# A change to a kernel

A Trainium2 kernel in raw Bass. Each change is traced through the code before it is run; then its result is given, and at the end why.

## The inputs

From the reference program:

~~~python
D_MODEL = 1024
BATCH = 1
SEQ = 256
DEPTH = 2
N_MEM = 256
HEAD_DIM = 64
ROPE_THETA = 500000.0
ROPE_FRACTION = 4
RMS_EPS = 1e-6
NEG_INF = -1e30
TINY = 1e-20
DSA_HEADS = 8
DSA_IDX_HEADS = 8
DSA_IDX_DIM = 32
DSA_TOPK = 256
DSA_QBLOCK = 128
MOBA_HEADS = 8
MOBA_BLOCK = 256
MOBA_TOPK = 3
MOBA_QBLOCK = 32
NSA_HEADS = 16
NSA_GROUPS = 4
NSA_CMP_LEN = 32
NSA_CMP_STRIDE = 16
NSA_SEL_LEN = 64
NSA_SEL_TOPK = 16
NSA_WINDOW = 512
NSA_QBLOCK = 32
NSA_FORCE = 1e4
MEM_HEADS = 4
MEM_HEAD_DIM = 128
D_FF = ((8 * D_MODEL + 3 * 256 - 1) // (3 * 256)) * 256
AB_SIZES = (DSA_HEADS * HEAD_DIM, HEAD_DIM, HEAD_DIM, DSA_IDX_HEADS * DSA_IDX_DIM, DSA_IDX_DIM, DSA_IDX_HEADS, MOBA_HEADS * HEAD_DIM, MOBA_HEADS * HEAD_DIM, MOBA_HEADS * HEAD_DIM)
AB_WIDTH = sum(AB_SIZES)
AB_MIX_WIDTH = (DSA_HEADS + MOBA_HEADS) * HEAD_DIM
C_SIZES = (NSA_HEADS * HEAD_DIM,) + (NSA_GROUPS * HEAD_DIM,) * 6 + (NSA_HEADS * 3,)
C_WIDTH = sum(C_SIZES)
C_MIX_WIDTH = NSA_HEADS * HEAD_DIM
def setup_inputs(seed=0):
    out = dict(first_inputs(seed))
    for name, value in second_inputs(seed + 1).items():
        if name != "x":
            out[name + "_2"] = value
    return out
def setup_inputs(seed=0):
    import zlib
    import numpy as np
    out = dict(_drawn_inputs(seed))
    spreads = {}
    factors = {'norm_mem': 8.0,
     'norm_mem_src': 7.384,
     'dsa_q_norm': 8.0,
     'dsa_k_norm': 8.0,
     'moba_q_norm': 8.0,
     'moba_k_norm': 8.0,
     'nsa_q_norm': 8.0,
     'nsa_kcmp_norm': 8.0,
     'nsa_ksel_norm': 8.0,
     'nsa_kwin_norm': 8.0,
     'nsa_cmp_pos_k': 7.731,
     'mem_q_norm': 8.0,
     'mem_k_norm': 8.0,
     'gm_ln_b_2': 20.39,
     'mla_q_norm_g_2': 8.0,
     'mla_kv_norm_g_2': 4.918,
     'hg_norm_g_2': 23.431,
     'ffn_norm_g_2': 3.654,
     'gm_ln_g_2': 8.0,
     'gm_b_s_2': 2.682,
     'ff_conv_b_2': 8.0}
    for name, (base, spread) in spreads.items():
        noise = np.random.default_rng([zlib.crc32(name.encode()), seed]).standard_normal(out[name].shape)
        drawn = base * np.exp(spread * noise) if base else spread * noise
        out[name] = jnp.asarray(drawn.astype(out[name].dtype))
    for name, factor in factors.items():
        out[name] = (out[name] * factor).astype(out[name].dtype)
    return out
~~~

## The kernel

This version passes the check below. Parts that the changes do not touch are left out, as marked.

~~~python
from contextlib import ExitStack
import numpy as np
import concourse.bass as bass
from concourse import mybir
F32 = mybir.dt.float32
I32 = mybir.dt.int32
ALU = mybir.AluOpType
ACT = mybir.ActivationFunctionType
AX_X = mybir.AxisListType.X
P = 128
TOK = 256
TT = TOK // P
D = 1024
DK = D // P
HD = 64
# ... lines 16 to 19 left out
AB_HEADS = 8
IDX_HEADS, IDX_DIM = 8, 32
NSA_HEADS, NSA_GROUPS = 16, 4
CMP_LEN, CMP_STRIDE = 32, 16
N_CMP = (TOK - CMP_LEN) // CMP_STRIDE + 1
# ... lines 25 to 37 left out
HALVES = (slice(0, P), slice(P, TOK))
# ... lines 39 to 68 left out
    for lin in plan:
        lin.tile0, lin.g0 = tile, group
        tile += lin.K * lin.N
        n = {"F": lin.N, "T": 2 * -(-lin.N // 4)}[lin.kind]
        lin.groups = n
# ... lines 74 to 81 left out
PLAN, FREER, TILES = make_plan()
# ... lines 83 to 88 left out
    at, out = 0, {}
# ... lines 90 to 99 left out
NORM_AB = (2 * AB_HEADS + AB_HEADS + 1) * HD
NORM_NSA = (NSA_HEADS + 2 * NSA_GROUPS) * HD
ROWS, NROWS = offsets([("ab", NORM_AB), ("nsa", NORM_NSA), ("kcmp", HD), ("memq0", MEM_DIM), ("memk0", MEM_DIM),
                       ("memq1", MEM_DIM), ("memk1", MEM_DIM), ("mla", MLA_QR + MLA_KVR)])
CONST, NCONST = offsets([("ident", P), ("ones", P), ("freq", 44), ("causal", TT * TOK), ("cmpmask", TT * 16),
# ... lines 105 to 112 stand in the diff
def build(nc, stream, adaw_d, crow_d, xin, memin, cols_d, rows_d, gmrows_d, gmws_d, cmpw_d, consts_d, pos_d, out_d):
    with ExitStack() as ctx:
# ... lines 115 to 121 left out
        rowt = sb("rowt", [P, NORM_AB])
# ... lines 123 to 130 left out
        stat = sb("stat", [P, 7, 56])
# ... lines 132 to 134 left out
        pair56 = ctx.enter_context(nc.psum_tensor("pair56", [P, 2, 512], F32))
        bank7 = ctx.enter_context(nc.psum_tensor("bank7", [P, 512], F32))
        banks = [pair01[:, 0, :], pair01[:, 1, :], *singles, pair56[:, 0, :], pair56[:, 1, :], bank7]
        spair = (pair56, pair01)
        SUMB, SB, TB = 4, (5, 6), (7, 3)
# ... lines 140 to 142 left out
        def sem(name):
            if name not in sems:
                sems[name] = ctx.enter_context(nc.semaphore(name))
            return sems[name]
        def view(at, *shape):
            n = int(np.prod(shape))
            v = arena[:, at:at + n]
            names = "abcde"[:len(shape)]
            if len(shape) > 1:
                v = v.rearrange(f"p ({' '.join(names)}) -> p {' '.join(names)}", **dict(zip(names[:-1], shape)))
            return v
        def col(name, i=0, n=1):
            at = COLS[name][0] + i
            return cols[:, at:at + n]
# ... lines 157 to 159 left out
        ident, ones = const("ident"), const("ones")
# ... lines 161 to 164 left out
        tm = view(TM, TT, 2688)
        qT, qrT, kT, kwT = view(QT, 8, TOK), view(QRT, 8, TOK), view(KT, 8, TOK), view(KWT, 4, TOK)
        oT = view(OT, 8, TOK)
        pb = view(PB, 3, 2, TOK)
        pT = view(PT, 2, 4, P)
        rtmp = view(QT, 4, TT, 44)
# ... lines 171 to 177 stand in the diff
        h1 = view(HID + 4224, 2, NSA_GROUPS, N_CMP)
        kcmp_tm = view(HID + 4352, 2, HD)
        kcmpT = view(HID + 4480, NSA_GROUPS * N_CMP)
        vcmp = view(HID + 4544, NSA_GROUPS, HD)
        blk = view(PB, 2, 2, CMP_LEN, N_CMP)
# ... lines 183 to 198 left out
        HGB = (5, 6, 7, 4)
        hg_lb = view(2048 * 8 + 3584, 8, DK)
        hg_o, hg_o2 = view(2048 * 2, TT, 1024), view(2048 * 3, TT, 1024)
        HG_OB, HG_TB = (3, 2, 5, 6), (7, 4)
# ... lines 203 to 264 left out
        def pair_jobs(c0, n, dst, d0):
            out = []
            for i in range(0, n, 2):
                m = min(2, n - i)
                out.append(dict(srcs=[tm[:, t, c0 + P * (i + j):c0 + P * (i + j + 1)] for j in range(m)
                                      for t in range(TT)], dst=dst[:, d0 + i:d0 + i + m, :]))
            return out
        turn_sets, n_turn = {}, [0]
        def add_turns(name, jobs):
            turn_sets[name] = (n_turn[0], jobs)
            n_turn[0] += len(jobs)
        dupk = view(HID + 1600, TT, 2 * HD)
        dupi = view(HID + 1856, TT, 4 * IDX_DIM)
        dupn = view(OT, TT, 8, 2 * HD)
        dupr = view(HID + 768, TT, 2 * HD)
# ... lines 280 to 294 stand in the diff
        add_turns("mla_a", pair_jobs(0, 2, view(HID, 3, TOK), 0) + [dict(srcs=[tm[:, t, 256:384] for t in range(TT)],
                                                                         dst=view(HID, 3, TOK)[:, 2:3, :])])
        add_turns("mla_kr", [dict(srcs=[dupr[:, t, :] for t in range(TT)], dst=krT.unsqueeze(1))])
        add_turns("mla_qr", pair_jobs(512, 4, qrT, 0))
# ... lines 299 to 329 left out
        def _(pool):
            def rows(n, name, at):
                o, w = ROWS[name]
                pool.dma_start(rowt[:, at:at + w], rows_d[:, o:o + w]).then_inc(sem("rows_in"), 16)
# ... lines 334 to 346 left out
            pool.wait_ge(sem("rows_in"), 16)
            pool.wait_ge(sem("rows_used0"), 1)
            rows(2, "memk0", rows(1, "memq0", 0))
            pool.wait_ge(sem("rows_in"), 48)
            pool.wait_ge(sem("rows_used1"), 1)
            rows(4, "kcmp", rows(3, "nsa", 0))
            pool.wait_ge(sem("rows_in"), 80)
            ada_tiles(0, ADA_T // 2 + ADA_RING)
            pool.wait_ge(sem("hid_free"), 1)
            pool.dma_start(view(HID, 2 * CMP_LEN * HD + 2 * HD), cmpw_d).then_inc(sem("cmpw_in"), 16)
            pool.wait_ge(sem("cmpw_in"), 16)
            pool.wait_ge(sem("rows_used2"), 1)
            rows(6, "memk1", rows(5, "memq1", 0))
            pool.wait_ge(sem("rows_in"), 112)
            pool.wait_ge(sem("rows_used3"), 1)
            rows(7, "mla", 0)
            pool.wait_ge(sem("rows_in"), 128)
# ... lines 364 to 372 left out
        def _(pe):
            seen, released = [0], [0]
            def mm(out, lhsT, rhs, start, stop):
                return nc.tensor.matmul(out, lhsT, rhs, start=start, stop=stop)
# ... lines 377 to 462 left out
            def h_ready(norm, kind="F"):
                base = H_DONE[norm]
                def ready(n, k, i):
                    if kind == "T":
                        n, i = 0, n
                        late = i == 0 and k == 2
                    else:
                        late = i == 0 and n == 1 and k == 2
                    if late and norm not in ("mem0", "mem1"):
                        norm_sum(norm, 1)
                    if n == 0 and i < TT:
                        pe.wait_ge(sem("h_done"), base + DK * i + k + 1)
                return ready
# ... lines 476 to 485 left out
            def turns(name, ready=None, value=1):
                first, jobs = turn_sets[name]
                if ready is not None:
                    pe.wait_ge(sem(ready), value)
                for j, job in enumerate(jobs, first):
                    if j >= 2:
                        pe.wait_ge(sem("turn_copied"), j - 1)
                    for b, src in enumerate(job["srcs"]):
                        last = nc.tensor.transpose(banks[TB[j % 2]][:, b * P:b * P + P], src, ident)
                    last.then_inc(sem("turned"), 1)
# ... lines 496 to 541 left out
            def ffn(i, norm):
                linear(f"up{i}", lambda k: h[:, k, :], h_ready(f"ffn{i}"), head=HEAD)
                linear(f"down{i}", lambda k: hid[:, k, :],
                       lambda n, k, i2: n == 0 and pe.wait_ge(sem("freed_dve"), FREER[PLAN[f"up{i}"].g0 + FT + k][1]),
                       norm=norm)
            def memory(i, norm):
# ... lines 548 to 552 left out
                pe.wait_ge(sem("turn_copied"), turn_sets[f"memq{i}"][0] + 2)
                lin = PLAN[f"memv{i}"]
                pe.wait_ge(sem("freed_dve"), FREER[lin.g0 + lin.groups - 1][1])
                attention(*(U_MEM0, U_MEM1)[i])
                pe.wait_ge(sem("o_read"), (U_MEM0, U_MEM1)[i][1])
                linear(f"memo{i}", lambda k: oT[:, k, :], norm=norm)
            def body():
# ... lines 560 to 613 stand in the diff
                for kind in range(3):
                    attention(*U_NSA[kind])
                pe.wait_ge(sem("o_read"), U_NSA[2][1])
                linear("nsa_out", lambda k: oT[:, k, :], norm="mem1")
                memory(1, "ffn1")
                ffn(1, "mix2_0")
                for i in range(LAYERS2):
                    hin = (lambda k: h[:, k, :])
                    if i % 3 == 0:
# ... lines 623 to 625 left out
                        for f in range(GM_INNER // P):
# ... lines 627 to 629 left out
                            for c in range(TT):
                                last = mm(banks[SB[j % 2]][:, c * P:c * P + P], gm_v[:, c, f * P:f * P + P],
                                          gm_ws[:, f // 2, :], True, True)
                            last.then_inc(sem("gm_mix"), 1)
# ... lines 634 to 637 left out
                    elif i % 3 == 1:
# ... lines 639 to 641 left out
                        pe.wait_ge(sem("turn_copied"), turn_sets["mla_a"][0] + 2)
# ... lines 643 to 647 left out
                        pe.wait_ge(sem("turn_copied"), turn_sets["mla_qr"][0] + 2)
                        g = PLAN["mla_v"].g0 + PLAN["mla_v"].groups - 1
                        pe.wait_ge(sem("freed_dve"), FREER[g][1])
                        pe.wait_ge(sem("freed_act"), FREER[PLAN["mla_kn"].g0 + MLA_HEADS - 1][1])
# ... lines 652 to 654 left out
                    else:
                        linear("hg_f", hin, h_ready(f"mix2_{i}"), head=HEAD)
                        linear("hg_q", hin)
                        def level(lv):
                            pe.wait_ge(sem("hg_QK"), lv + 1)
                            n = hg_first[lv]
                            Q, K = (hg_Qs[lv % 2], hg_Ks[lv % 2]) if lv < 8 else (hg_q, hg_k)
# ... lines 662 to 741 left out
        def _(act):
            seq = [0]
            def link(ins):
                seq[0] += 1
                ins.then_inc(sem("act_chain"), 1)
                act.wait_ge(sem("act_chain"), seq[0])
# ... lines 748 to 766 left out
                    act.wait_ge(sem("freed_dve"), FREER[lin.g0 + k][1])
# ... lines 768 to 774 left out
                            act.wait_ge(sem("freed_dve"), FREER[lin.g0 + k][1])
# ... lines 776 to 782 left out
            def turn_copies(name):
                first, jobs = turn_sets[name]
                for j, job in enumerate(jobs, first):
                    act.wait_ge(sem("turned"), j + 1)
                    n = len(job["srcs"])
                    nc.scalar.copy(job["dst"], banks[TB[j % 2]][:, 0:n * P].rearrange("p (a t) -> p a t", t=TOK)
                                   ).then_inc(sem("turn_copied"), 1)
# ... lines 790 to 817 left out
            def roots(before, value, src, n, scale, after):
                act.wait_ge(sem(before), value)
                nc.scalar.activation(src, src, ACT.Sqrt, bias=EPS_COL[0:n], scale=scale).then_inc(sem(after), 1)
# ... lines 821 to 826 left out
            def conv(i):
# ... lines 828 to 839 left out
                def gate(t):
                    act.wait_ge(sem("freed_dve"), FREER[lin.g0 + t][1])
# ... lines 842 to 856 left out
            def body():
# ... lines 858 to 863 left out
                act.wait_ge(sem("angles_done"), 1)
# ... lines 865 to 895 stand in the diff
                squares("mem1")
# ... lines 897 to 899 left out
                for i in range(LAYERS2):
                    if i % 3 == 0:
                        lin = PLAN[f"gm_v{i}"]
                        for q in range(8):
                            act.wait_ge(sem("freed_dve"), FREER[lin.g0 + q][1])
# ... lines 905 to 972 left out
        def _(dve):
            seq = [0]
            def link(ins):
                seq[0] += 1
                ins.then_inc(sem("dve_chain"), 1)
                dve.wait_ge(sem("dve_chain"), seq[0])
# ... lines 979 to 1009 left out
                    add(n, slice(0, TOK)).then_inc(sem("freed_dve"), 1)
# ... lines 1011 to 1023 left out
                            add(n, HALVES[1]).then_inc(sem("freed_dve"), 1)
# ... lines 1025 to 1033 left out
                        V.tensor_copy(dst(n % 2, n // 2 * 512, w), banks[g % 2][:, 0:w]).then_inc(sem("freed_dve"), 1)
                    else:
                        V.tensor_copy(dst(n), banks[g % 2][:, 0:TOK]).then_inc(sem("freed_dve"), 1)
# ... lines 1037 to 1040 left out
                dve.wait_ge(sem("freed_dve"), FREER[lin.g0 + lin.groups - 1][1])
# ... lines 1042 to 1053 left out
            def rotate(src, heads, dim, rot, f0, tmp):
                half = rot // 2
                for t in range(TT):
                    v = src[:, t, :].rearrange("p (h d) -> p h d", d=dim)
                    a, b = v[:, :, 0:half], v[:, :, half:rot]
                    c = rope[:, 0, t, f0:f0 + half].unsqueeze(1).broadcast_to([P, heads, half])
                    s = rope[:, 1, t, f0:f0 + half].unsqueeze(1).broadcast_to([P, heads, half])
                    n = heads * half
                    w = [tmp[:, i * n:(i + 1) * n].rearrange("p (h d) -> p h d", d=half) for i in range(4)]
                    V.tensor_tensor(w[0], a, c, ALU.mult)
                    V.tensor_tensor(w[1], b, s, ALU.mult)
                    V.tensor_tensor(w[2], b, c, ALU.mult)
                    link(V.tensor_tensor(w[3], a, s, ALU.mult))
                    V.tensor_tensor(a, w[0], w[1], ALU.subtract)
                    link(V.tensor_tensor(b, w[2], w[3], ALU.add))
# ... lines 1069 to 1125 left out
                    ins.then_inc(sem("freed_dve"), 1)
# ... lines 1127 to 1137 left out
                                           y[:, 2:TOK], ALU.mult, ALU.add).then_inc(sem("freed_dve"), 1)
                    if t >= FT:
                        dve.wait_ge(sem("freed_dve"), FREER[g][1])
# ... lines 1141 to 1168 left out
            def memory(i):
# ... lines 1170 to 1176 left out
                    dve.wait_ge(sem("freed_dve"), FREER[lin.g0 + lin.groups - 1][1])
# ... lines 1178 to 1189 left out
                dve.wait_ge(sem("rows_in"), 16 * (3 if i == 0 else 7))
# ... lines 1191 to 1194 left out
                V.engine_nop().then_inc(sem("rows_used1" if i == 0 else "rows_used3"), 1)
# ... lines 1196 to 1198 left out
            def body():
                link(V.memset(stat[:, :, :], 0.0))
                V.memset(stat[:, 0, 0:1], EPS).then_inc(sem("eps_done"), 1)
# ... lines 1202 to 1215 left out
                for w, quarter in ((0, 0.25), (1, 0.0)):
                    dst = rtmp[:, w, :, :]
# ... lines 1218 to 1230 left out
                def mem_source(i):
                    for k in range(DK):
# ... lines 1233 to 1241 stand in the diff
                    V.reciprocal(rstd[:, 1, :], rstd[:, 0, :]).then_inc(sem("rstd_read"), 1)
                    dve.wait_ge(sem("rstd_read"), n)
                    for k in range(DK):
# ... lines 1245 to 1301 stand in the diff
                        return
                    for qt in range(TT):
                        ins = V.max(out=top8[:, qt, :], in_=score[:, qt, :])
# ... lines 1305 to 1313 left out
                residual("ab_out", "mem0", col("norm_mem0", 0, DK))
                memory(0)
                mem_source(1)
# ... lines 1317 to 1397 stand in the diff
                memory(1)
                V.engine_nop().then_inc(sem("gm_free"), 1)
# ... lines 1400 to 1406 left out
                for i in range(LAYERS2):
                    gate, gain = fin[:, 0, 0:DK], fin[:, 1, DK:2 * DK]
                    modulation(i, 1)
                    if i % 3 == 0:
# ... lines 1411 to 1425 left out
                        V.engine_nop().then_inc(sem("gm_var"), 1)
# ... lines 1427 to 1448 left out
                        dve.wait_ge(sem("freed_dve"), FREER[lin.g0 + lin.groups - 1][1])
# ... lines 1450 to 1462 left out
                        dve.wait_ge(sem("rows_in"), 16 * 8)
# ... lines 1464 to 1472 left out
                        dve.wait_ge(sem("freed_dve"), FREER[PLAN["mla_qr"].g0 + 1][1])
# ... lines 1474 to 1550 left out
                                          banks[(lin.g0 + g) % 2][:, :]).then_inc(sem("freed_dve"), 1)
# ... lines 1552 to 1620 left out
        lin = PLAN[name]
# ... lines 1622 to 1626 left out
        tiles = w.reshape(k, P, n, P).transpose(0, 2, 1, 3)
# ... lines 1628 to 1635 left out
def constants():
# ... lines 1637 to 1649 left out
    parts = {"ident": np.eye(P), "ones": np.ones((P, P)), "causal": causal, "cmpmask": cmpmask, "cmpvalid": valid,
# ... lines 1651 to 1653 left out
def kernel(**inputs):
    import concourse.bacc as _bacc
    from concourse.bass_utils import run_bass_kernel_spmd as _run
    a = {k: np.asarray(v) for k, v in inputs.items()}
    def cut(w, sizes):
# ... lines 1659 to 1666 stand in the diff
        parts[f"up{i}"], parts[f"down{i}"] = a["ffn_w_in"][i], a["ffn_w_out"][i]
    for i in range(LAYERS2):
        parts[f"cup{i}"], parts[f"cdown{i}"] = a["ff_w_up_2"][i], a["ff_w_down_2"][i]
# ... lines 1670 to 1679 left out
    both = lambda v: np.concatenate([v, v], axis=0)
# ... lines 1681 to 1687 left out
    for i in range(LAYERS2):
        cols[f"mix2_{i}"], cols[f"ffn2_{i}"] = column(a["mix_norm_g_2"][i]), column(a["ffn_norm_g_2"][i])
        cols[f"ada_b{i}"], cols[f"conv_b{i}"] = column(a["ada_b_2"][i]), column(a["ff_conv_b_2"][i])
# ... lines 1691 to 1697 stand in the diff
            "kcmp": a["nsa_kcmp_norm"][0], "memq0": a["mem_q_norm"][0], "memk0": a["mem_k_norm"][0],
            "memq1": a["mem_q_norm"][1], "memk1": a["mem_k_norm"][1],
            "mla": np.concatenate([a["mla_q_norm_g_2"][0], a["mla_kv_norm_g_2"][0]])}
    gmrows = np.stack([row(np.concatenate([a["gm_ln_g_2"][j], a["gm_ln_b_2"][j], a["gm_b_s_2"][j].reshape(-1)]))
# ... lines 1702 to 1705 left out
    pos = np.concatenate([a[n].reshape(TT, P).T for n in ("positions", "positions_2")], axis=1)
# ... lines 1707 to 1724 left out
~~~

## The check

Each version is built for the chip and then run in the instruction-level simulator with its race detector on. The run must end, and the outputs must be finite and agree with the reference within bounds. A version can fail by a data race, a semaphore race, a deadlock, NaN or inf, wrong values, a read of memory that it has not written, or a refusal by the build. The simulator fills memory that was never written with NaN and refuses most reads of bytes that still belong to an earlier tile.

## Change 1, to the kernel above

~~~diff
--- before.py
+++ after.py
@@ -105,8 +105,10 @@
                          ("cmpvalid", TT), ("levels", 8 * P), ("tri", P)])
 CONST_EARLY = CONST["causal"][0]
 GMROW = 2 * GM_INNER + GM_GROUPS * P
-AB_Q, AB_K, AB_BQ, AB_BK, AB_IQ, AB_IK, AB_AV, AB_BV, AB_IW = 0, 512, 576, 1088, 1600, 1856, 1888, 1952, 2464
-NS_Q, NS_KS, NS_KW, NS_KC, NS_VC, NS_VS, NS_VW, NS_G = 0, 1024, 1280, 1536, 1792, 2048, 2304, 2560
+AB_IQ, AB_IK, AB_IW, AB_AV, AB_K, AB_Q, AB_BQ, AB_BK, AB_BV = 0, 256, 288, 384, 448, 512, 1024, 1536, 2048
+NS_KC, NS_VC, NS_Q, NS_KS, NS_KW, NS_VS, NS_VW, NS_G = 0, 256, 512, 1536, 1792, 2048, 2304, 2560
+AB_PARTS = ((AB_K, 9), (AB_BQ, 8), (AB_BK, 8))
+NS_PARTS = ((NS_Q, 8), (NS_Q + 512, 8), (NS_KS, 8))
 HID, TM, QT = 0, 5632, 11008
 QRT, KT, KWT, OT, PB, PT, MEMS = QT + 2048, QT + 4096, QT + 6144, QT + 7168, QT + 9216, QT + 10752, QT + 11776
 ARENA = MEMS + 2 * DK * TOK
@@ -171,7 +173,7 @@
         memT, mT = view(MEMS, DK, TOK), view(MEMS + DK * TOK, DK, TOK)
         selmask = view(HID, TT, TOK)
         score = view(HID + 512, TT, TOK)
-        relu = view(HID + 1024, TT, TOK)
+        relu = view(HID + 2112, 3, 4, TOK)
         top8 = view(HID + 1536, TT, 8)
         w1k, w1v = view(HID, CMP_LEN, HD), view(HID + 2048, CMP_LEN, HD)
         w2 = view(HID + 4096, 2, HD)
@@ -280,15 +282,15 @@
         add_turns("idx", [dict(srcs=[tm[:, t, AB_IQ + P * j:AB_IQ + P * j + P] for j in range(2) for t in range(TT)],
                                dst=qrT[:, 0:2, :]),
                           dict(srcs=[dupi[:, t, :] for t in range(TT)], dst=qrT[:, 2:3, :])])
-        add_turns("ab", pair_jobs(AB_Q, 4, qT, 0) + pair_jobs(AB_BQ, 4, qT, 4)
-                  + [dict(srcs=[dupk[:, t, :] for t in range(TT)], dst=kT[:, 0:1, :])]
-                  + pair_jobs(AB_BK, 4, kT, 1))
+        add_turns("ab0", pair_jobs(AB_Q, 4, qT, 0) + [dict(srcs=[dupk[:, t, :] for t in range(TT)], dst=kT[:, 0:1, :])])
+        add_turns("ab1", pair_jobs(AB_BQ, 4, qT, 4))
+        add_turns("ab2", pair_jobs(AB_BK, 4, kT, 1))
         for i in range(2):
             add_turns(f"memk{i}", pair_jobs(0, 4, kT, 0))
             add_turns(f"memq{i}", pair_jobs(1024, 4, qT, 0))
             if i == 0:
+                add_turns("nsa_c", pair_jobs(NS_KC, 4, qrT, 0))
                 add_turns("nsa_q", pair_jobs(NS_Q, 8, qT, 0))
-                add_turns("nsa_c", pair_jobs(NS_KC, 4, qrT, 0))
                 add_turns("nsa_k", [dict(srcs=[dupn[:, t, g + j, :] for j in range(2) for t in range(TT)],
                                          dst=(kT if g < 4 else kwT)[:, g % 4:g % 4 + 2, :]) for g in range(0, 8, 2)])
                 add_turns("nsa_qr", pair_jobs(NS_Q, 8, qrT, 0))
@@ -560,54 +562,70 @@
                 pe.wait_ge(sem("const_in"), 16)
                 for k in range(DK):
                     norm_part("mix0", k)
-                def memory_norm(group):
+                def idx_batch(b):
+                    if b >= 1:
+                        pe.wait_ge(sem("idx_relu"), 2 * b)
+                    for hd in range(4 * (b % 2), 4 * (b % 2) + 4):
+                        r = 32 * (hd % 4)
+                        last = mm(banks[SB[hd // 2 % 2]][:, hd % 2 * TOK:hd % 2 * TOK + TOK],
+                                  qrT[r:r + 32, hd // 4, b // 2 * P:b // 2 * P + P], qrT[r:r + 32, 2, :], True, True)
+                        if hd % 2:
+                            last.then_inc(sem("idx_scores"), 1)
+                def ab_between(group):
                     if group == 1:
                         for k in range(DK):
                             norm_part("mem", k)
-                linear("ab_in", lambda k: h[:, k, :], first_ready, memory_norm)
-                turns("idx", "idx_rope")
-                pe.wait_ge(sem("turn_copied"), turn_sets["idx"][0] + 2)
-                for qt in range(TT):
-                    for hd in range(IDX_HEADS):
-                        j = qt * IDX_HEADS + hd
-                        b = 32 * (hd % 4)
-                        if j >= 2:
-                            pe.wait_ge(sem("idx_read"), j - 1)
-                        mm(banks[SB[j % 2]][:, 0:TOK], qrT[b:b + 32, hd // 4, qt * P:qt * P + P],
-                           qrT[b:b + 32, 2, :], True, True).then_inc(sem("idx_scores"), 1)
-                turns("ab", "ab_rope")
-                pe.wait_ge(sem("turn_copied"), turn_sets["ab"][0] + len(turn_sets["ab"][1]))
-                pe.wait_ge(sem("idx_read"), TT * IDX_HEADS)
+                    if group == 2:
+                        turns("idx", "idx_rope")
+                    if group == 3:
+                        pe.wait_ge(sem("turn_copied"), turn_sets["idx"][0] + 2)
+                    if 3 <= group < 7:
+                        idx_batch(group - 3)
+                    if group in (5, 7, 9):
+                        turns(f"ab{group // 2 - 2}", "ab_rope", group // 2 - 1)
+                linear("ab_in", lambda k: h[:, k, :], first_ready, ab_between)
+                pe.wait_ge(sem("turn_copied"), turn_sets["ab2"][0] + len(turn_sets["ab2"][1]))
+                pe.wait_ge(sem("idx_relu"), 8)
                 attention(*U_MOBA)
                 attention(*U_DSA)
                 pe.wait_ge(sem("o_read"), U_DSA[1])
                 linear("ab_out", lambda k: oT[:, k, :], norm="mem0")
                 memory(0, "ffn0")
                 ffn(0, "mix1")
-                linear("nsa_in", lambda k: h[:, k, :], h_ready("mix1", "T"))
-                turns("nsa_q", "nsa_normed")
-                turns("nsa_c")
-                turns("nsa_k", "nsa_rope")
-                pe.wait_ge(sem("cmpw_in"), 16)
-                pe.wait_ge(sem("blk_done"), 2)
-                for kv, w1 in enumerate((w1k, w1v)):
-                    for l in range(CMP_LEN):
-                        for e in range(2):
-                            last = mm(banks[e][0:HD, kv * 64:kv * 64 + 2 * N_CMP],
-                                      w1[HD * e:HD * e + HD, l, :], blk[HD * e:HD * e + HD, kv, :, l, :],
-                                      l == 0, l == CMP_LEN - 1)
-                last.then_inc(sem("cmp1_done"), 1)
-                pe.wait_ge(sem("cmp_silu"), 1)
-                mm(banks[1][0:NSA_GROUPS * N_CMP, 128:128 + HD], h1[0:HD, 0, :, :].rearrange("p g n -> p (g n)"),
-                   w2[0:HD, 0, :], True, True)
-                for g in range(NSA_GROUPS):
-                    last = mm(banks[1][0:N_CMP, 192 + g * HD:192 + (g + 1) * HD], h1[0:HD, 1, g, :], w2[0:HD, 1, :],
-                              True, True)
-                last.then_inc(sem("cmp2_done"), 1)
-                pe.wait_ge(sem("kcmp_normed"), 1)
-                mm(banks[0][:, 256:256 + NSA_GROUPS * N_CMP],
-                   kcmp_tm[0:NSA_GROUPS * N_CMP, :, :].rearrange("p a d -> p (a d)"),
-                   ident[0:NSA_GROUPS * N_CMP, 0:NSA_GROUPS * N_CMP], True, True).then_inc(sem("kcmp_turned"), 1)
+                def compress():
+                    pe.wait_ge(sem("cmpw_in"), 16)
+                    pe.wait_ge(sem("blk_done"), 2)
+                    for kv, w1 in enumerate((w1k, w1v)):
+                        for l in range(CMP_LEN):
+                            for e in range(2):
+                                last = mm(banks[SB[e]][0:HD, kv * 64:kv * 64 + 2 * N_CMP],
+                                          w1[HD * e:HD * e + HD, l, :], blk[HD * e:HD * e + HD, kv, :, l, :],
+                                          l == 0, l == CMP_LEN - 1)
+                    last.then_inc(sem("cmp1_done"), 1)
+                def compress_out():
+                    pe.wait_ge(sem("cmp_silu"), 1)
+                    mm(banks[SB[1]][0:NSA_GROUPS * N_CMP, 128:128 + HD],
+                       h1[0:HD, 0, :, :].rearrange("p g n -> p (g n)"), w2[0:HD, 0, :], True, True)
+                    for g in range(NSA_GROUPS):
+                        last = mm(banks[SB[1]][0:N_CMP, 192 + g * HD:192 + (g + 1) * HD], h1[0:HD, 1, g, :],
+                                  w2[0:HD, 1, :], True, True)
+                    last.then_inc(sem("cmp2_done"), 1)
+                def nsa_between(group):
+                    if group == 2:
+                        turns("nsa_c", "freed_dve", FREER[PLAN["nsa_in"].g0 + 1][1])
+                    if group == 4:
+                        compress()
+                    if group == 5:
+                        compress_out()
+                    if group == 7:
+                        pe.wait_ge(sem("kcmp_normed"), 1)
+                        mm(banks[SB[0]][:, 256:256 + NSA_GROUPS * N_CMP],
+                           kcmp_tm[0:NSA_GROUPS * N_CMP, :, :].rearrange("p a d -> p (a d)"),
+                           ident[0:NSA_GROUPS * N_CMP, 0:NSA_GROUPS * N_CMP], True, True).then_inc(sem("kcmp_turned"), 1)
+                        turns("nsa_q", "nsa_normed", 2)
+                    if group == 9:
+                        turns("nsa_k", "nsa_rope")
+                linear("nsa_in", lambda k: h[:, k, :], h_ready("mix1", "T"), nsa_between)
                 turns("nsa_qr", "nsa_q_rope")
                 pe.wait_ge(sem("turn_copied"), turn_sets["nsa_qr"][0] + len(turn_sets["nsa_qr"][1]))
                 pe.wait_ge(sem("kcmp_done"), 1)
@@ -865,31 +883,53 @@
                 nc.scalar.activation(rope[:, :, :, :].rearrange("p a t f -> p (a t f)"),
                                      rtmp[:, 0:2, :, :].rearrange("p a t f -> p (a t f)"),
                                      ACT.Sin).then_inc(sem("rope_done"), 1)
-                roots("ab_sums", 1, stat[:, 1, 0:TT * 25], P, 1.0 / HD, "ab_root")
+                def idx_relu(b):
+                    for a in range(2):
+                        act.wait_ge(sem("idx_scores"), 2 * b + a + 1)
+                        if b >= 3:
+                            act.wait_ge(sem("idx_read"), b - 2)
+                        nc.scalar.activation(relu[:, b % 3, 2 * a:2 * a + 2, :],
+                                             banks[SB[a]][:, :].rearrange("p (a t) -> p a t", a=2), ACT.Relu
+                                             ).then_inc(sem("idx_relu"), 1)
+                def ab_roots(i):
+                    roots("ab_sums", i + 1, stat[:, 1, 0:TT * AB_PARTS[i][1]], P, 1.0 / HD, "ab_root")
                 turn_copies("idx")
-                turn_copies("ab")
+                idx_relu(0)
+                ab_roots(0)
+                idx_relu(1)
+                idx_relu(2)
+                turn_copies("ab0")
+                ab_roots(1)
+                idx_relu(3)
+                turn_copies("ab1")
+                ab_roots(2)
+                turn_copies("ab2")
                 attention(*U_MOBA)
                 attention(*U_DSA)
                 squares("mem0")
                 memory(0, "ffn0")
                 gates("up0", 0)
                 squares("mix1")
-                roots("nsa_sums", 1, stat[:, 1, 0:TT * 24], P, 1.0 / HD, "nsa_root")
-                act.wait_ge(sem("nsa_gate_in"), 1)
-                nc.scalar.activation(stat[:, 5:7, 0:48], tm[:, :, NS_G:NS_G + 48], ACT.Sigmoid
-                                     ).then_inc(sem("nsa_gates"), 1)
-                turn_copies("nsa_q")
+                def nsa_roots(i):
+                    roots("nsa_sums", i + 1, stat[:, 1, 0:TT * NS_PARTS[i][1]], P, 1.0 / HD, "nsa_root")
                 turn_copies("nsa_c")
-                turn_copies("nsa_k")
+                nsa_roots(0)
                 act.wait_ge(sem("cmp1_done"), 1)
                 for kv in range(2):
                     for e in range(2):
                         ins = nc.scalar.activation(
                             h1[0:HD, kv, e:4:2, :],
-                            banks[e][0:HD, kv * 64:kv * 64 + 2 * N_CMP].rearrange(
+                            banks[SB[e]][0:HD, kv * 64:kv * 64 + 2 * N_CMP].rearrange(
                                 "p (a n) -> p a n", a=2), ACT.Silu)
                 ins.then_inc(sem("cmp_silu"), 1)
+                nsa_roots(1)
                 roots("kcmp_sums", 1, stat[0:NSA_GROUPS * N_CMP, 2, 0:1], NSA_GROUPS * N_CMP, 1.0 / HD, "kcmp_root")
+                turn_copies("nsa_q")
+                nsa_roots(2)
+                turn_copies("nsa_k")
+                act.wait_ge(sem("nsa_gate_in"), 1)
+                nc.scalar.activation(stat[:, 5:7, 0:48], tm[:, :, NS_G:NS_G + 48], ACT.Sigmoid
+                                     ).then_inc(sem("nsa_gates"), 1)
                 turn_copies("nsa_qr")
                 for kind in range(3):
                     attention(*U_NSA[kind])
@@ -1233,9 +1273,7 @@
                         ins = V.tensor_scalar(mT[:, k, :], memT[:, k, :], col(f"norm_mem_src{i}", k), None, ALU.mult)
                     ins.then_inc(sem("mT_done"), 1)
                 normalise("mix0", col("norm_mix0", 0, DK), 0)
-                def memory_norm(group):
-                    if group != 1:
-                        return
+                def memory_norm():
                     n = ROOTS["mem"] + 1
                     dve.wait_ge(sem("mem_in"), 16)
                     dve.wait_ge(sem("root_done"), n)
@@ -1245,57 +1283,73 @@
                         ins = V.tensor_tensor(memT[:, k, :], memT[:, k, :], rstd[:, 1, :], ALU.mult)
                     link(ins)
                     mem_source(0)
-                def queries_keys(group):
-                    if group != 2 * (AB_AV // 512) + 1:
-                        return
-                    dve.wait_ge(sem("freed_dve"), FREER[PLAN["ab_in"].g0 + group][1])
+                def heads_normed(part, c0, heads, row, sums_sig, root_sig, value, scratch):
+                    sums = stat[:, 1, 0:TT * heads]
+                    src = tm[:, :, c0:c0 + heads * HD]
+                    sq = view(scratch, TT, heads * HD)
+                    link(V.tensor_tensor(sq, src, src, ALU.mult))
+                    V.tensor_reduce(sums, sq.rearrange("p t (h d) -> p (t h) d", d=HD), AX_X, ALU.add
+                                    ).then_inc(sem(sums_sig), 1)
+                    dve.wait_ge(sem(root_sig), value)
+                    link(V.reciprocal(sums, sums))
+                    for t in range(TT):
+                        v = src[:, t].rearrange("p (h d) -> p h d", d=HD)
+                        link(V.tensor_tensor(v, v, sums[:, t * heads:(t + 1) * heads].unsqueeze(2)
+                                             .broadcast_to([P, heads, HD]), ALU.mult))
+                        ins = V.tensor_tensor(src[:, t], src[:, t], rowt[:, row:row + heads * HD], ALU.mult)
+                    return ins
+                def queries_keys(i):
+                    c0, heads = AB_PARTS[i]
+                    link(heads_normed(i, c0, heads, c0 - AB_K, "ab_sums", "ab_root", i + 1, OT))
+                    rotate(tm[:, :, c0:c0 + heads * HD], heads, HD, 16, 0, view(OT + 1152, 512))
+                    if i == 0:
+                        for t in range(TT):
+                            ins = V.tensor_copy(dupk[:, t, :].rearrange("p (a d) -> p a d", a=2),
+                                                tm[:, t, AB_K:AB_K + HD].unsqueeze(1).broadcast_to([P, 2, HD]))
+                    else:
+                        ins = V.engine_nop()
+                    ins.then_inc(sem("ab_rope"), 1)
+                def index_rope():
                     dve.wait_ge(sem("rope_done"), 1)
-                    tmp = view(KT, 1024)
-                    rotate(tm[:, :, AB_IQ:AB_IQ + 288], IDX_HEADS + 1, IDX_DIM, IDX_DIM // 4, 8, tmp)
+                    rotate(tm[:, :, AB_IQ:AB_IQ + 288], IDX_HEADS + 1, IDX_DIM, IDX_DIM // 4, 8, view(KT, 1024))
                     for t in range(TT):
                         ins = V.tensor_copy(dupi[:, t, :].rearrange("p (a d) -> p a d", a=4),
                                             tm[:, t, AB_IK:AB_IK + IDX_DIM].unsqueeze(1).broadcast_to([P, 4, IDX_DIM]))
                     ins.then_inc(sem("idx_rope"), 1)
-                    sums = stat[:, 1:3, :].rearrange("p a b -> p (a b)")[:, 0:TT * 25]
-                    sq = view(QT, TT, NORM_AB)
-                    src = tm[:, :, 0:NORM_AB]
-                    link(V.tensor_tensor(sq, src, src, ALU.mult))
-                    V.tensor_reduce(sums, sq.rearrange("p t (h d) -> p (t h) d", d=HD), AX_X, ALU.add
-                                    ).then_inc(sem("ab_sums"), 1)
-                    dve.wait_ge(sem("rows_in"), 16)
-                    dve.wait_ge(sem("ab_root"), 1)
-                    link(V.reciprocal(sums, sums))
-                    for t in range(TT):
-                        v = src[:, t].rearrange("p (h d) -> p h d", d=HD)
-                        link(V.tensor_tensor(v, v, sums[:, t * 25:(t + 1) * 25].unsqueeze(2).broadcast_to([P, 25, HD]),
-                                             ALU.mult))
-                        ins = V.tensor_tensor(src[:, t], src[:, t], rowt[:, 0:NORM_AB], ALU.mult)
+                def index_scores(b):
+                    qt = b // 2
+                    for hd in range(4 * (b % 2), 4 * (b % 2) + 4):
+                        dve.wait_ge(sem("idx_relu"), 2 * b + hd % 4 // 2 + 1)
+                        w = tm[:, qt, AB_IW + hd:AB_IW + hd + 1]
+                        r = relu[:, b % 3, hd % 4, :]
+                        if hd == 0:
+                            ins = V.tensor_scalar(score[:, qt, :], r, w, None, ALU.mult)
+                        else:
+                            ins = V.scalar_tensor_tensor(score[:, qt, :], r, w, score[:, qt, :], ALU.mult, ALU.add)
                         link(ins)
-                    V.engine_nop().then_inc(sem("rows_used0"), 1)
-                    rotate(src, 25, HD, 16, 0, view(KT, 1024))
-                    for t in range(TT):
-                        ins = V.tensor_copy(dupk[:, t, :].rearrange("p (a d) -> p a d", a=2),
-                                            tm[:, t, AB_K:AB_K + HD].unsqueeze(1).broadcast_to([P, 2, HD]))
-                    ins.then_inc(sem("ab_rope"), 1)
+                    V.engine_nop().then_inc(sem("idx_read"), 1)
                 def panels(group):
-                    memory_norm(group)
-                    queries_keys(group)
+                    lin = PLAN["ab_in"]
+                    dve.wait_ge(sem("freed_dve"), FREER[lin.g0 + group][1])
+                    if group == 1:
+                        index_rope()
+                    if group == 2:
+                        memory_norm()
+                    if group == 3:
+                        dve.wait_ge(sem("rows_in"), 16)
+                        queries_keys(0)
+                    if group == 5:
+                        queries_keys(1)
+                        index_scores(0)
+                        index_scores(1)
+                    if group == 7:
+                        queries_keys(2)
+                        V.engine_nop().then_inc(sem("rows_used0"), 1)
+                        index_scores(2)
+                        index_scores(3)
                 evacuate("ab_in", lambda t, c, w: tm[:, t, c:c + w], panels)
-                lin = PLAN["ab_in"]
-                dve.wait_ge(sem("freed_dve"), FREER[lin.g0 + lin.groups - 1][1])
                 dve.wait_ge(sem("const_late"), 16)
                 for qt in range(TT):
-                    for hd in range(IDX_HEADS):
-                        j = qt * IDX_HEADS + hd
-                        dve.wait_ge(sem("idx_scores"), j + 1)
-                        w = tm[:, qt, AB_IW + hd:AB_IW + hd + 1]
-                        s = banks[SB[j % 2]][:, 0:TOK]
-                        dst = score[:, qt, :] if hd == 0 else relu[:, j % 2, :]
-                        ins = V.tensor_scalar(dst, s, 0.0, w, ALU.max, ALU.mult)
-                        ins.then_inc(sem("idx_read"), 1)
-                        dve.wait_ge(sem("idx_read"), j + 1)
-                        if hd:
-                            link(V.tensor_tensor(score[:, qt, :], score[:, qt, :], dst, ALU.add))
                     link(V.tensor_tensor(score[:, qt, :], score[:, qt, :], causal[:, qt, :], ALU.add))
                 def top_round(i):
                     if i >= TOPK // 8:
@@ -1317,81 +1371,73 @@
                 up_tiles(0)
                 residual("down0", "mix1", col("norm_mix1", 0, DK), None, ada_tiles((3, 2, 2, 2, 2, 2)))
                 V.engine_nop().then_inc(sem("hid_free"), 1)
-                def normed_heads(group):
-                    if group != 2 * ((NORM_NSA - 1) // 512) + 1:
-                        return
-                    dve.wait_ge(sem("freed_dve"), FREER[PLAN["nsa_in"].g0 + group][1])
-                    sums = stat[:, 1, 0:TT * 24]
-                    src = tm[:, :, 0:NORM_NSA]
-                    sq = view(QT, TT, NORM_NSA)
-                    link(V.tensor_tensor(sq, src, src, ALU.mult))
-                    V.tensor_reduce(sums, sq.rearrange("p t (h d) -> p (t h) d", d=HD), AX_X, ALU.add
-                                    ).then_inc(sem("nsa_sums"), 1)
-                    dve.wait_ge(sem("rows_in"), 16 * 5)
-                    dve.wait_ge(sem("nsa_root"), 1)
-                    link(V.reciprocal(sums, sums))
-                    for t in range(TT):
-                        v = src[:, t].rearrange("p (h d) -> p h d", d=HD)
-                        link(V.tensor_tensor(v, v, sums[:, t * 24:(t + 1) * 24].unsqueeze(2).broadcast_to([P, 24, HD]),
-                                             ALU.mult))
-                        ins = V.tensor_tensor(src[:, t], src[:, t], rowt[:, 0:NORM_NSA], ALU.mult)
-                        if t == 0:
-                            link(ins)
-                    ins.then_inc(sem("nsa_normed"), 1)
-                def rotated_keys(group):
-                    if group != 2 * ((NORM_NSA - 1) // 512) + 3:
-                        return
-                    dve.wait_ge(sem("nsa_normed"), 1)
+                def query_parts(i):
+                    c0, heads = NS_PARTS[i]
+                    return heads_normed(i, c0, heads, c0 - NS_Q, "nsa_sums", "nsa_root", i + 1, KT)
+                def rotated_keys():
                     rotate(tm[:, :, NS_KS:NS_KS + 512], 8, HD, 16, 0, view(HID + 4800, 512))
                     for t in range(TT):
                         ins = V.tensor_copy(dupn[:, t].rearrange("p h (a d) -> p h a d", a=2),
                                             tm[:, t, NS_KS:NS_KS + 512].rearrange("p (h d) -> p h d", d=HD)
                                             .unsqueeze(2).broadcast_to([P, 8, 2, HD]))
                     ins.then_inc(sem("nsa_rope"), 1)
+                def windows():
+                    first, jobs = turn_sets["nsa_c"]
+                    dve.wait_ge(sem("turn_copied"), first + len(jobs))
+                    for kv in range(2):
+                        for pr in range(2):
+                            steps = qrT[:, 2 * kv + pr, :].rearrange("p (m r) -> p r m", r=CMP_STRIDE)
+                            for a in range(CMP_LEN // CMP_STRIDE):
+                                pos = col("pos_k" if kv == 0 else "pos_v", a * CMP_STRIDE, CMP_STRIDE)
+                                ins = V.tensor_tensor(blk[:, kv, pr, a * CMP_STRIDE:(a + 1) * CMP_STRIDE, :],
+                                                      steps[:, :, a:a + N_CMP],
+                                                      pos.unsqueeze(2).broadcast_to([P, CMP_STRIDE, N_CMP]), ALU.add)
+                        ins.then_inc(sem("blk_done"), 1)
+                rows = NSA_GROUPS * N_CMP
+                def compressed():
+                    dve.wait_ge(sem("cmp2_done"), 1)
+                    kc = kcmp_tm[0:rows, 0, :]
+                    link(V.tensor_copy(kc, banks[SB[1]][0:rows, 128:128 + HD]))
+                    V.tensor_copy(vcmp[0:N_CMP, :, :],
+                                  banks[SB[1]][0:N_CMP, 192:448].rearrange("p (g d) -> p g d", g=4))
+                    link(V.tensor_tensor(kcmp_tm[0:rows, 1, :], kc, kc, ALU.mult))
+                    V.tensor_reduce(stat[0:rows, 2, 0:1], kcmp_tm[0:rows, 1, :], AX_X, ALU.add
+                                    ).then_inc(sem("kcmp_sums"), 1)
+                    dve.wait_ge(sem("kcmp_root"), 1)
+                    link(V.reciprocal(stat[0:rows, 2, 1:2], stat[0:rows, 2, 0:1]))
+                    gain = rowt[0:rows, NORM_NSA:NORM_NSA + HD]
+                    link(V.scalar_tensor_tensor(kcmp_tm[0:rows, 1, :], kc, stat[0:rows, 2, 1:2], gain,
+                                                ALU.mult, ALU.mult))
+                    V.tensor_copy(kcmp_tm[0:rows, 0, :], kcmp_tm[0:rows, 1, :]).then_inc(sem("kcmp_normed"), 1)
                 def panels(group):
-                    normed_heads(group)
-                    rotated_keys(group)
+                    dve.wait_ge(sem("freed_dve"), FREER[PLAN["nsa_in"].g0 + group][1])
+                    if group == 3:
+                        windows()
+                        dve.wait_ge(sem("rows_in"), 16 * 5)
+                        query_parts(0).then_inc(sem("nsa_normed"), 1)
+                    if group == 5:
+                        query_parts(1).then_inc(sem("nsa_normed"), 1)
+                    if group == 6:
+                        compressed()
+                    if group == 7:
+                        link(query_parts(2))
+                        V.engine_nop().then_inc(sem("rows_used2"), 1)
+                        rotated_keys()
+                    if group == 8:
+                        dve.wait_ge(sem("kcmp_turned"), 1)
+                        V.tensor_copy(kcmpT, banks[SB[0]][:, 256:256 + rows]).then_inc(sem("kcmp_done"), 1)
+                        first, jobs = turn_sets["nsa_q"]
+                        dve.wait_ge(sem("turn_copied"), first + len(jobs))
+                        rotate(tm[:, :, NS_Q:NS_Q + 1024], NSA_HEADS, HD, 16, 0, view(HID + 4800, 512))
+                        V.engine_nop().then_inc(sem("nsa_q_rope"), 1)
                 evacuate("nsa_in", lambda t, c, w: tm[:, t, c:c + w], panels)
                 lin = PLAN["nsa_in"]
                 dve.wait_ge(sem("freed_dve"), FREER[lin.g0 + lin.groups - 1][1])
                 V.engine_nop().then_inc(sem("nsa_gate_in"), 1)
-                first, jobs = turn_sets["nsa_c"]
-                dve.wait_ge(sem("turn_copied"), first + len(jobs))
-                for kv in range(2):
-                    for pr in range(2):
-                        steps = qrT[:, 2 * kv + pr, :].rearrange("p (m r) -> p r m", r=CMP_STRIDE)
-                        for a in range(CMP_LEN // CMP_STRIDE):
-                            pos = col("pos_k" if kv == 0 else "pos_v", a * CMP_STRIDE, CMP_STRIDE)
-                            ins = V.tensor_tensor(blk[:, kv, pr, a * CMP_STRIDE:(a + 1) * CMP_STRIDE, :],
-                                                  steps[:, :, a:a + N_CMP],
-                                                  pos.unsqueeze(2).broadcast_to([P, CMP_STRIDE, N_CMP]), ALU.add)
-                    ins.then_inc(sem("blk_done"), 1)
-                first, jobs = turn_sets["nsa_k"]
-                dve.wait_ge(sem("turn_copied"), first + len(jobs))
-                first, jobs = turn_sets["nsa_q"]
-                dve.wait_ge(sem("turn_copied"), first + len(jobs))
-                rotate(tm[:, :, NS_Q:NS_Q + 1024], NSA_HEADS, HD, 16, 0, view(HID + 4800, 512))
-                dve.wait_ge(sem("cmp2_done"), 1)
-                rows = NSA_GROUPS * N_CMP
-                kc = kcmp_tm[0:rows, 0, :]
-                link(V.tensor_copy(kc, banks[1][0:rows, 128:128 + HD]))
-                V.tensor_copy(vcmp[0:N_CMP, :, :], banks[1][0:N_CMP, 192:448].rearrange("p (g d) -> p g d", g=4))
-                link(V.tensor_tensor(kcmp_tm[0:rows, 1, :], kc, kc, ALU.mult))
-                V.tensor_reduce(stat[0:rows, 2, 0:1], kcmp_tm[0:rows, 1, :], AX_X, ALU.add).then_inc(sem("kcmp_sums"), 1)
-                dve.wait_ge(sem("kcmp_root"), 1)
-                link(V.reciprocal(stat[0:rows, 2, 1:2], stat[0:rows, 2, 0:1]))
-                gain = rowt[0:rows, NORM_NSA:NORM_NSA + HD]
-                link(V.scalar_tensor_tensor(kcmp_tm[0:rows, 1, :], kc, stat[0:rows, 2, 1:2], gain, ALU.mult, ALU.mult))
-                V.tensor_copy(kcmp_tm[0:rows, 0, :], kcmp_tm[0:rows, 1, :]).then_inc(sem("kcmp_normed"), 1)
-                dve.wait_ge(sem("kcmp_normed"), 1)
-                V.engine_nop().then_inc(sem("rows_used2"), 1)
                 dve.wait_ge(sem("nsa_gates"), 1)
                 gv = stat[:, 5:7, 0:48].rearrange("p t (h c) -> p t h c", c=3)
                 for t in range(TT):
                     link(V.tensor_scalar(gv[:, t, :, 0], gv[:, t, :, 0], const("cmpvalid")[:, t:t + 1], None, ALU.mult))
-                dve.wait_ge(sem("kcmp_turned"), 1)
-                V.tensor_copy(kcmpT, banks[0][:, 256:256 + rows]).then_inc(sem("kcmp_done"), 1)
-                V.engine_nop().then_inc(sem("nsa_q_rope"), 1)
                 for kind in range(3):
                     attention(*U_NSA[kind])
                 residual("nsa_out", "mem1", col("norm_mem1", 0, DK))
@@ -1659,8 +1705,8 @@
         return np.split(w, np.cumsum(sizes)[:-1], axis=1)
     aq, ak, av, iq, ik, iw, bq, bk, bv = cut(a["ab_w_in"][0], [512, 64, 64, 256, 32, 8, 512, 512, 512])
     q, kc, vc, ks, vs, kw, vw, gt = cut(a["nsa_w_in"][0], [1024] + [256] * 6 + [48])
-    parts = {"ab_in": np.concatenate([aq, ak, bq, bk, iq, ik, av, bv, iw], 1), "ab_out": a["ab_w_out"][0],
-             "nsa_in": np.concatenate([q, ks, kw, kc, vc, vs, vw, gt], 1), "nsa_out": a["nsa_w_out"][0]}
+    parts = {"ab_in": np.concatenate([iq, ik, iw, np.zeros((D, 88), np.float32), av, ak, aq, bq, bk, bv], 1), "ab_out": a["ab_w_out"][0],
+             "nsa_in": np.concatenate([kc, vc, q, ks, kw, vs, vw, gt], 1), "nsa_out": a["nsa_w_out"][0]}
     for i in range(2):
         parts[f"memk{i}"], parts[f"memv{i}"] = np.split(a["mem_w_kv"][i], 2, axis=1)
         parts[f"memq{i}"], parts[f"memo{i}"] = a["mem_w_q"][i], a["mem_w_o"][i]
@@ -1691,7 +1737,7 @@
         cols[f"conv_w{i}"] = np.concatenate([column(a["ff_conv_w_2"][i, j]) for j in range(3)], 1)
     row = lambda v: np.broadcast_to(v, (P, v.size))
     rep = lambda v, n: np.tile(v, n)
-    rows = {"ab": np.concatenate([rep(a["dsa_q_norm"][0], 8), a["dsa_k_norm"][0], rep(a["moba_q_norm"][0], 8),
+    rows = {"ab": np.concatenate([a["dsa_k_norm"][0], rep(a["dsa_q_norm"][0], 8), rep(a["moba_q_norm"][0], 8),
                                   rep(a["moba_k_norm"][0], 8)]),
             "nsa": np.concatenate([rep(a["nsa_q_norm"][0], 16), rep(a["nsa_ksel_norm"][0], 4),
                                    rep(a["nsa_kwin_norm"][0], 4)]),
~~~

### Trace

1. The hunks, in order.
   - Constants: AB and NSA columns are reordered, and `AB_PARTS` and `NS_PARTS` are added.
   - `relu` becomes 3×4×256 at HID+2112.
   - Turn sets: `ab` splits into `ab0`, `ab1`, `ab2`, and `nsa_c` moves before `nsa_q`.
   - PE: index scores, turns and compression move into per-group callbacks on banks 5, 6 (`SB`) and 7, 3 (`TB`). The final waits change.
   - ACT: new `idx_relu`, and roots in three parts.
   - DVE: `heads_normed`, `index_scores`, `windows` and `compressed` run in `panels`.
   - Host: weight columns and gain rows are reordered.

2. Layout. `[iq, ik, iw, 88 zeros, av, ak, aq, bq, bk, bv]` starts at 0, 256, 288, 296, 384, 448, 512, 1024, 1536, 2048 and ends at 2560. That matches the AB constants. N is 20, so there are 10 groups, two per 512 columns. NSA runs 0, 256, 512, 1536, 1792, 2048, 2304, 2560. Gain rows: `c0 - AB_K` gives 0, 576, 1088, with k (64) first, then q (512), as packed. NSA gives 0, 512, 1024. These agree.

3. Scratch. `relu` covers HID+2112 to HID+5184, below TM at 5632; `dupi` ends at 2112. The AB `sq` is at most 2·576 = 1152 in OT, and the rotate scratch of 288 follows at 1152. The NSA `sq` is 1024 in KT, before `nsa_k` is copied there. `blk` is 1920 floats over PB and PT, read before attention starts. No overlap shows.

4. Turn numbering. `idx` 0–1, `ab0` 2–4, `ab1` 5–6, `ab2` 7–8, then memk and memq, `nsa_c`, `nsa_q`, `nsa_k`, `nsa_qr`. PE and ACT use the same order. In groups 5, 7, 9, `group // 2 - 2` is 0, 1, 2 and the awaited `ab_rope` is 1, 2, 3. Consistent.

5. Does the AB schedule deadlock?
   - PE group 2 waits for `idx_rope`, raised in DVE `panels(1)`. Batches 0 to 3 go out in groups 3 to 6, each after `idx_relu` 2b.
   - ACT runs relu 0, root 0 (`panels(3)`), relu 1, relu 2, `ab0`, root 1 (`panels(5)`), relu 3, `ab1`, root 2 (`panels(7)`).
   - Relu 3 reuses slot 0 after `idx_read` ≥ 1, raised in `panels(5)` after `queries_keys(1)`, whose root precedes relu 3 on ACT.
   - Every wait looks back, so there is no cycle.

6. Does the NSA schedule deadlock? `windows` in `panels(3)` needs the `nsa_c` copies, turned at PE group 2. `compress` at group 4 needs `blk_done` 2. The Silu precedes root 1. `compressed` in `panels(6)` needs `cmp2_done` from PE group 5. PE group 7 needs `kcmp_normed` and `nsa_normed` 2. Root 2 follows the `nsa_q` copies. `panels(8)` needs `kcmp_turned`. No cycle.

7. DVE hazards. In `heads_normed` the t=0 gain multiply has no link of its own, but the linked t=1 multiply follows it. The Trainium skill's PSUM page calls the VectorE queue strict FIFO, and the next readers come after the wait on that later instruction. `index_scores` links every accumulation, so the `score` chain is ordered and `idx_read` follows a finished read.

8. Row tiles in `idx_batch`. Heads 0 and 1 use `qrT[0:32]` and `qrT[32:64]`, and both write `banks[SB[0]]`, columns 0–255 and 256–511, with nothing between. Formerly neighbouring heads went to `SB[j % 2]`, different banks, and a bank was rewritten only after `idx_read`. The skill's PSUM page states that TensorE writes from different row tiles into one bank × quadrant collide and that software must keep them apart. Tile (0,·) and tile (32,·) now target bank 5 back to back. On the chip this is a bank conflict; whether the simulator models it is not shown.

9. The removed PE waits. Formerly PE waited `idx_read` ≥ 16 before `attention(*U_MOBA)`. Those increments came from DVE after `evacuate("ab_in", ...)`, so they also proved that all ten groups had left banks 0 and 1. Now PE waits only for `turn_copied` of `ab2` and `idx_relu` ≥ 8. Does either imply that groups 8 and 9 are evacuated?
   - `idx_relu` 8 is ACT's relu of batch 3, needing at most DVE's `idx_read` 1 and ab root 2, in `panels(5)`.
   - `ab2` copies need `ab_rope` 3, raised inside `queries_keys(2)` in `panels(7)`.
   - After that increment DVE still runs `index_scores(2)` and `index_scores(3)`, then evacuates groups 8 and 9.
   So neither does. PE may reach attention while both last panels are in PSUM.

10. Does attention touch those banks? `spair = (pair56, pair01)`, and `pair01` is `banks[0]` and `banks[1]`, which `evacuate` reads as `banks[g % 2]`. The second score pair would overwrite groups 8 and 9, the BV columns 2048–2559. The body of `attention` is left out. `memory` waits explicitly for `freed_dve` of the last `memv` group just before `attention`, and the mla path does likewise, which suggests attention makes no such wait itself. The timing is adverse: DVE has eight score accumulations and their links to do, while PE needs only two turns and their copies.

11. The same at `nsa_in`. Formerly `kcmp_done` and `nsa_q_rope` came after all groups were evacuated. Both are now in `panels(8)`, before groups 9, 10, 11. N is 21, so there are 12 groups. PE issues group 11 after bank release by group 9, but nothing printed waits for groups 10 and 11 before `attention(*U_NSA[0])`. The same gap recurs.

12. Could reading V close it? P·V needs DVE's softmax work, which follows `evacuate` in DVE order, so the V reads are probably ordered. The score write into `pair01` comes earlier and has no such dependency in the printed lines, unless a left-out wait in attention holds the second pair.

13. Compression on `SB`: e = 0, rows 0–63, goes to bank 5 and e = 1, rows 64–127, to bank 6, so row tiles stay apart. `compress_out` waits for `cmp_silu`, and the transpose into bank 5 for `kcmp_normed`. Sound.

14. Weighing. Layout, counts and cycles close. The same-bank row tiles (step 8) come first in program order, but their detection is uncertain. The lost evacuation order (steps 9–11) is an unordered PE write against a DVE read of banks 0 and 1, and depends only on the left-out attention having no wait. Both are memory conflicts, so the forecast is a data race on PSUM.

Verdict before the run: it fails with a data race (chance of passing: 27 in 100).

### Result

The version failed with a data race.

~~~text
PsumBankConflict: PSUM bank conflict (core 0): PE WRITE(pair56) and the earlier PE WRITE(pair56) both use PSUM bank 5, partitions 0-31, and nothing orders them: the earlier instruction is PE instruction #55 and engine PE is only synchronized with PE instructions through #46. PSUM collision: two Tensor Engine matmuls from different row tiles (stationary operands at SBUF partitions 0 and 32, tiling mode 32x128) write the same PSUM bank quadrant (partitions 0-127 and 0-127) without ordering. The PE array runs different row tiles of one tiling mode concurrently; on trn2 this is NRT error 1004 (PSUM_COLLISION) at 4 or more fp32 columns per matmul and silently wrong sums at 1-2 columns.
Prior Instruction I-560 :  PE Matmult wait:S[turn_copied]>=2 out=[dt.float32@pair56_set:[[1024, 128], [1, 256]]] in=[dt.float32@arena_set+13568:[[26880, 32], [1, 256]], dt.float32@arena_set+13056:[[26880, 32], [1, 128]]] start_tensor_calc=True stop_tensor_calc=True tile_size=(32, 128) tile_position=(0, 0) 
Current Instruction I-561 :  PE Matmult out=[dt.float32@pair56_set+256:[[1024, 128], [1, 256]]] in=[dt.float32@arena_set+873728:[[26880, 32], [1, 256]], dt.float32@arena_set+873216:[[26880, 32], [1, 128]]] start_tensor_calc=True stop_tensor_calc=True tile_size=(32, 128) tile_position=(32, 0)  update:S[idx_scores]++1
~~~

## Trying a fix

Step 8 found this fault. PE #55 (I-560, tile_position (0, 0)) and I-561 (tile_position (32, 0)) are heads 0 and 1 in bank 5, and PE is synchronized only through #46. Heads `hd` and `hd + 4` share a row tile, so pairing those per bank needs no wait. Step 9's likely gap is also closed.

~~~diff
--- before.py
+++ after.py
@@ -566,10 +566,10 @@
                     if b >= 1:
                         pe.wait_ge(sem("idx_relu"), 2 * b)
-                    for hd in range(4 * (b % 2), 4 * (b % 2) + 4):
-                        r = 32 * (hd % 4)
-                        last = mm(banks[SB[hd // 2 % 2]][:, hd % 2 * TOK:hd % 2 * TOK + TOK],
-                                  qrT[r:r + 32, hd // 4, b // 2 * P:b // 2 * P + P], qrT[r:r + 32, 2, :], True, True)
-                        if hd % 2:
-                            last.then_inc(sem("idx_scores"), 1)
+                    for a in range(2):
+                        r = 32 * (2 * (b % 2) + a)
+                        for e in range(2):
+                            last = mm(banks[SB[a]][:, e * TOK:e * TOK + TOK],
+                                      qrT[r:r + 32, e, b // 2 * P:b // 2 * P + P], qrT[r:r + 32, 2, :], True, True)
+                        last.then_inc(sem("idx_scores"), 1)
                 def ab_between(group):
                     if group == 1:
@@ -587,4 +587,5 @@
                 pe.wait_ge(sem("turn_copied"), turn_sets["ab2"][0] + len(turn_sets["ab2"][1]))
                 pe.wait_ge(sem("idx_relu"), 8)
+                pe.wait_ge(sem("freed_dve"), FREER[PLAN["ab_in"].g0 + PLAN["ab_in"].groups - 1][1])
                 attention(*U_MOBA)
                 attention(*U_DSA)
@@ -1319,8 +1320,9 @@
                 def index_scores(b):
                     qt = b // 2
-                    for hd in range(4 * (b % 2), 4 * (b % 2) + 4):
-                        dve.wait_ge(sem("idx_relu"), 2 * b + hd % 4 // 2 + 1)
+                    for s in range(4):
+                        hd = 2 * (b % 2) + s // 2 + 4 * (s % 2)
+                        dve.wait_ge(sem("idx_relu"), 2 * b + s // 2 + 1)
                         w = tm[:, qt, AB_IW + hd:AB_IW + hd + 1]
-                        r = relu[:, b % 3, hd % 4, :]
+                        r = relu[:, b % 3, s, :]
                         if hd == 0:
                             ins = V.tensor_scalar(score[:, qt, :], r, w, None, ALU.mult)
~~~

Each bank now receives one row tile per batch, and the next batch waits for both `idx_relu` reads. The increment counts stay the same, and DVE takes the weight of the head in each slot. The sum runs over heads 0, 4, 1, 5, 2, 6, 3, 7, so rounding may differ slightly. The added `freed_dve` wait depends on no attention work and makes no cycle. An unseen arena overlap or a fault in left-out lines remains the main risk. Chance of passing: 70 in 100.

The patched version passed the check.

The pass confirms that pairing heads `hd` and `hd + 4` per bank removes the conflict; the patched version was not run on a chip. It is a cure without an added wait in `idx_batch`, and the batch scheme is kept. The `freed_dve` wait before `attention(*U_MOBA)` rests on a guess at the left-out `attention`. No run tested it alone. If `attention` already orders its writes to banks 0 and 1 after those reads, the wait is not needed.

## Why change 1 failed

The rule is in the Trainium skill's PSUM page: TensorE runs different row tiles concurrently, and software must order their writes to one bank and quadrant. Disjoint columns do not help. Before the change, the loop alternated `SB[j % 2]` and waited for `idx_read` before reusing a bank. A chip would be harmed: that page gives error 1004 from 4 fp32 columns per matmul, and these outputs are far wider.

The trace in hindsight. The forecast was right. Step 8 decided it and named the exact pair; the result settles its doubt whether the simulator models row-tile conflicts.

Step 11 is false in "nothing printed waits for groups 10 and 11": ACT waits for `nsa_gate_in`, raised after the last `nsa_in` group's `freed_dve`, before `turn_copies("nsa_qr")`, and PE awaits those copies before attention. "The same gap recurs" therefore falls, and with it step 14's inclusion of step 11 in the lost order.

Steps 9 and 10 leave a likely second fault at `ab_in`. Step 10 rests on the left-out `attention`, and step 12 guesses with "probably". The patched version adds the wait there, but no run had the bank repair without it, so the runs neither show nor exclude that fault.

To carry over. When small-K matmuls are packed several to a PSUM bank, compare each pair's stationary start partition as well as its columns: different row tiles of one tiling mode in one bank and quadrant need a wait or an explicit drain between them, or separate banks.
